# A change to a kernel

A Trainium2 kernel in Tile. Each change is traced through the code before it is run; then its result is given, and at the end why.

## The inputs

From the reference program:

~~~python
D_MODEL = 1024
BATCH = 1
SEQ = 512
DEPTH = 1
HEAD_DIM = 64
MIX_WIDTH = D_MODEL
FOX_WIDTH = MIX_WIDTH // 2
SB_WIDTH = MIX_WIDTH - FOX_WIDTH
N_FOX_HEADS = FOX_WIDTH // HEAD_DIM
N_SB_HEADS = SB_WIDTH // HEAD_DIM
IN_PROJ_WIDTH = 3 * FOX_WIDTH + 3 * SB_WIDTH + N_FOX_HEADS
Q_BLOCK = 128
N_MEM = 256
N_XATTN_HEADS = 4
XATTN_HEAD_DIM = D_MODEL // N_XATTN_HEADS
N_GROUPS = 4
EXPERTS_PER_GROUP = 4
N_EXPERTS = N_GROUPS * EXPERTS_PER_GROUP
TOP_K_IN_GROUP = 2
D_FF_EXPERT = D_MODEL // 4
EPS = 1e-6
kernel_name = "hymba_fox_stickbreak_hmoe_layer"
_drawn_inputs = setup_inputs
def setup_inputs(seed: int = 0) -> dict:
    key = jax.random.key(seed)
    ks = jax.random.split(key, 24)
    f32 = jnp.float32
    nrm = lambda k, shape, scale: jax.random.normal(k, shape, f32) * scale
    gain = lambda k, shape: 1.0 + 0.02 * jax.random.normal(k, shape, f32)
    L = DEPTH
    return {
        "x": jax.random.normal(ks[0], (BATCH, SEQ, D_MODEL), f32),
        "mem": jax.random.normal(ks[1], (BATCH, N_MEM, D_MODEL), f32),
        "norm_mix": gain(ks[2], (L, D_MODEL)),
        "w_in": nrm(ks[3], (L, D_MODEL, IN_PROJ_WIDTH), D_MODEL ** -0.5),
        "b_forget": 3.0 + 0.5 * jax.random.normal(ks[4], (L, N_FOX_HEADS), f32),
        "norm_fox_out": gain(ks[5], (L, FOX_WIDTH)),
        "norm_sb_out": gain(ks[6], (L, SB_WIDTH)),
        "w_out": nrm(ks[7], (L, MIX_WIDTH, D_MODEL), MIX_WIDTH ** -0.5),
        "norm_xattn": gain(ks[8], (L, D_MODEL)),
        "norm_mem": gain(ks[9], (L, D_MODEL)),
        "w_xq": nrm(ks[10], (L, D_MODEL, D_MODEL), D_MODEL ** -0.5),
        "w_xkv": nrm(ks[11], (L, D_MODEL, 2 * D_MODEL), D_MODEL ** -0.5),
        "w_xo": nrm(ks[12], (L, D_MODEL, D_MODEL), D_MODEL ** -0.5),
        "norm_ffn": gain(ks[13], (L, D_MODEL)),
        "w_router_group": nrm(ks[14], (L, D_MODEL, N_GROUPS), D_MODEL ** -0.5),
        "b_router_group": nrm(ks[15], (L, N_GROUPS), 0.01),
        "w_router_expert": nrm(ks[16], (L, D_MODEL, N_EXPERTS), D_MODEL ** -0.5),
        "b_router_expert": nrm(ks[17], (L, N_EXPERTS), 0.01),
        "w_exp_gate": nrm(ks[18], (L, N_EXPERTS, D_MODEL, D_FF_EXPERT), D_MODEL ** -0.5),
        "w_exp_up": nrm(ks[19], (L, N_EXPERTS, D_MODEL, D_FF_EXPERT), D_MODEL ** -0.5),
        "w_exp_down": nrm(ks[20], (L, N_EXPERTS, D_FF_EXPERT, D_MODEL), D_FF_EXPERT ** -0.5),
        "norm_final": gain(ks[21], (D_MODEL,)),
    }
def setup_inputs(seed=0):
    import zlib
    import numpy as np
    out = dict(_drawn_inputs(seed))
    spreads = {}
    factors = {'norm_fox_out': 3.122,
     'norm_sb_out': 3.081,
     'norm_xattn': 8.0,
     'norm_mem': 8.0,
     'norm_ffn': 2.87,
     'b_router_group': 64.0,
     'b_router_expert': 6.866,
     'norm_final': 7.56}
    for name, (base, spread) in spreads.items():
        noise = np.random.default_rng([zlib.crc32(name.encode()), seed]).standard_normal(out[name].shape)
        drawn = base * np.exp(spread * noise) if base else spread * noise
        out[name] = __import__('jax').numpy.asarray(drawn.astype(out[name].dtype))
    for name, factor in factors.items():
        out[name] = (out[name] * factor).astype(out[name].dtype)
    return out
~~~

## The kernel

This version passes the check below. Parts that the changes do not touch are left out, as marked.

~~~python
import itertools
from contextlib import ExitStack
import numpy as np
import concourse.bass as bass
import concourse.tile as tile
from concourse import mybir
from concourse.bass import ds
from concourse.masks import make_identity
F32 = mybir.dt.float32
F32R = mybir.dt.float32r
BF = mybir.dt.bfloat16
I32 = mybir.dt.int32
AF = mybir.ActivationFunctionType
OP = mybir.AluOpType
AX = mybir.AxisListType
PSUM = bass.MemoryType.PSUM
DRAM = bass.MemoryType.DRAM
S = 512
D = 1024
NT = 4
KT = 8
M = 256
HD = 64
NH = 8
XH = 4
NE = 16
FF = 256
CAP = 128
EPS = 1e-6
NEG = -1e30
LATE = NE - 2
def layer(ctx, tc, a, out, dbg=None):
# ... lines 33 to 41 left out
    def pool(c, name, bufs=1, space=None, side=None):
        kw = dict(name=name, bufs=bufs, reuse_waits="tile")
        if space is not None:
            kw["space"] = space
        if side is not None:
            kw["side"] = side
        return c.enter_context(tc.tile_pool(**kw))
# ... lines 49 to 53 left out
    W = {}
    def ring(**kinds):
        for kind, ps in kinds.items():
            W[kind] = itertools.cycle([(p, n) for p, n in ps for _ in range(n)])
    def wtile(kind, shape, dt):
        p, n = next(W[kind])
        return p.tile([128] + shape, dt, name=kind, bufs=n)
    def wload(src, shape):
        raw = wtile("w", shape, F32)
        o = 0
        for s in src:
            n = s.shape[-1]
            nc.sync.dma_start(raw[:, :, o:o + n], s)
            o += n
        return raw
    def wsplit(raw, shape):
        h = wtile("wh", shape, F32R)
        l = wtile("wl", shape, F32R)
        nc.scalar.copy(h, raw)
        nc.vector.tensor_sub(l, raw, h)
        return h, l
    def wget(src, shape):
        return wsplit(wload([src], shape), shape)
    def kmaj(w, cols):
        return w[:, cols].rearrange("(k p) c -> p k c", p=128)
    def rstd_of(ss, width):
        v = small.tile([128, 1], F32, name="rv")
        y = small.tile([128, 1], F32, name="ry")
        t = small.tile([128, 1], F32, name="rt")
        r = small.tile([128, 1], F32, name="rr")
        nc.scalar.activation(y, ss, AF.Ln, bias=eps, scale=1.0 / width)
        nc.scalar.activation(y, y, AF.Exp, scale=-0.5)
        nc.vector.tensor_scalar(v, ss, -0.5 / width, -0.5 * EPS, op0=OP.mult, op1=OP.add)
        nc.vector.scalar_tensor_tensor(t, y, y, v, op0=OP.mult, op1=OP.mult)
        nc.vector.scalar_tensor_tensor(r, t, 1.5, y, op0=OP.add, op1=OP.mult)
        return r
    def rms(wk, src, gain, dst, width):
        junk = wk.tile([128, D], BF, name="junk", bufs=1)
        ss = small.tile([128, 1], F32, name="ss")
        nc.scalar.activation(junk[:, :width], src, AF.Square, accum_out=ss)
        r = rstd_of(ss, width)
        nc.vector.scalar_tensor_tensor(dst, src, r, gain, op0=OP.mult, op1=OP.mult)
    def gain_bc(p, vec, width, bufs):
        g = p.tile([128, width], F32, name="gain", bufs=bufs)
        nc.gpsimd.dma_start(g, vec.partition_broadcast(128))
        return g
    def to_fm(ps, src, dh, dl, off, nk=8, k0=0):
        for half in range(nk // 4):
            pt = next(ps) if hasattr(ps, "__next__") else ps.tile([128, 4, 128], F32, name="tr")
            for j in range(4):
                k = half * 4 + j
                nc.tensor.transpose(pt[:, j, :], src[:, k * 128:(k + 1) * 128], ident)
            sl = (slice(None), slice(k0 + half * 4, k0 + half * 4 + 4), slice(off, off + 128))
            last = (nc.scalar.copy(dh[sl], pt), nc.vector.tensor_sub(dl[sl], pt, dh[sl]))
        return last
    def mm3(o, lhs, rhs, start, stop):
        (lh, ll), (rh, rl) = lhs, rhs
        nc.tensor.matmul(o, lh, rh, start=start, stop=False)
        nc.tensor.matmul(o, lh, rl, start=False, stop=False)
        nc.tensor.matmul(o, ll, rh, start=False, stop=stop)
    nc.scalar.preload_act_table_set("natural_log_exp_and_others")
    ident = consts.tile([128, 128], F32, name="ident")
    make_identity(nc, ident)
    eps = consts.tile([128, 1], F32, name="eps")
    nc.vector.memset(eps, EPS)
    identb = consts.tile([128, 128], BF, name="identb")
    nc.vector.tensor_copy(identb, ident)
    def affine(t, pattern, op, fill, base, cm):
        nc.gpsimd.affine_select(out=t, in_=t, pattern=pattern, compare_op=op,
                                fill=fill, base=base, channel_multiplier=cm)
    mark("ph1const")
    HO = hop.tile([128, NT, D], F32, name="HO")
# ... lines 126 to 130 left out
    negc = pc.tile([128, 128], BF, name="negc")
    nc.gpsimd.memset(negc, 0.0)
    affine(negc, [[1, 128]], OP.is_ge, NEG, 0, -1)
    negs = pc.tile([128, 128], BF, name="negs")
    nc.gpsimd.memset(negs, 0.0)
    affine(negs, [[1, 128]], OP.is_gt, NEG, 0, -1)
    tuneg = pc.tile([128, 512], F32, name="tuneg")
    nc.gpsimd.memset(tuneg, -1.0)
    affine(tuneg[:, 384:], [[-1, 128]], OP.is_ge, 0.0, 0, 1)
    one2 = pc.tile([2, S], F32, name="one2")
    nc.gpsimd.memset(one2, 1.0)
    vp = pool(c1, "vp", side="right")
    V = vp.tile([128, NT, D], F32, name="V")
    ps1 = ExitStack()
    pj = pool(ps1, "pj", bufs=2, space=PSUM)
    trp = pool(ps1, "trp", bufs=1, space=PSUM)
    zp = pool(ps1, "zp", bufs=1, space=PSUM)
    lgp = pool(ps1, "lgp", bufs=1, space=PSUM)
# ... lines 149 to 151 left out
    mh = mp.tile([128, KT, M], F32R, name="mh")
    ml = mp.tile([128, KT, M], F32R, name="ml")
    cu = ExitStack()
    up = pool(cu, "up", side="left")
    uh = up.tile([128, KT, S], F32R, name="uh")
    ul = up.tile([128, KT, S], F32R, name="ul")
    def three():
        while True:
            for p, n in ((trp, "tr"), (lgp, "lg"), (op_, "o4")):
                yield p.tile([128, 4, 128], F32, name=n)
    mark("norm")
    crow = pc.tile([64, S], F32R, name="crow")
    def forget(ff):
        fe = nw.tile([128, NT, 8], F32, name="fe", bufs=1)
# ... lines 166 to 168 left out
        lf = nw.tile([128, NT, 64], F32, name="lf", bufs=1)
# ... lines 170 to 172 left out
        cps = zp.tile([64, S], F32, name="Z", bufs=3)
# ... lines 174 to 176 left out
        ctmp = nw.tile([64, S], F32R, name="ctmp", bufs=1)
# ... lines 178 to 180 left out
    def v_load(g, c, only=None):
        lo = g * 1536 + 1024 + c * 256
        extra = g == 0 and c == 0
        raws = []
        for kh in (range(2) if only is None else (only,)):
            rows = w_in[kh * 512:(kh + 1) * 512, :].rearrange("(k p) c -> p k c", p=128)
            srcs = [rows[:, :, lo:lo + 256]] + ([rows[:, :, 3072:3080]] if extra else [])
            raws.append(wload(srcs, [4, 264 if extra else 256]))
        return raws
    def v_split(raws):
        return [wsplit(raw, list(raw.shape[1:])) for raw in raws]
    def v_tile(g, c, ws, t, ff=None):
        n = 264 if ff else 256
        tl = slice(t * 128, (t + 1) * 128)
        vps = pj.tile([128, n], F32, name="pj")
        for k in range(KT):
            h, l = ws[k // 4]
            mm3(vps, (uh[:, k, tl], ul[:, k, tl]), (h[:, k % 4, :], l[:, k % 4, :]),
                k == 0, k == KT - 1)
        nc.scalar.copy(V[:, t, g * 512 + c * 256:g * 512 + c * 256 + 256], vps[:, 0:256])
        if ff:
            nc.vector.tensor_add(ff[0][:, t, :], vps[:, 256:264], ff[1])
    def v_proj(g, c):
        extra = g == 0 and c == 0
        raws = v_load(g, c)
        with ExitStack() as after:
            for r in (done if extra else ()):
                after.enter_context(tc.issue_after(r.ins))
            ws = v_split(raws)
        if extra:
            bf = nw.tile([128, 8], F32, name="bf", bufs=1)
            nc.gpsimd.dma_start(bf, a["b_forget"][0].partition_broadcast(128))
            ff = nw.tile([128, NT, 8], F32, name="ff", bufs=1)
        for t in range(NT):
            v_tile(g, c, ws, t, (ff, bf) if extra else None)
        if extra:
            forget(ff)
    def qk_proj(g, p):
        res = []
        for which in range(2):
            lo = g * 1536 + which * 512 + p * 128
            h, l = wget(kmaj(w_in, slice(lo, lo + 128)), [KT, 128])
            ps = pj.tile([128, S], F32, name="pj")
            for k in range(KT):
                mm3(ps, (h[:, k, :], l[:, k, :]), (uh[:, k, :], ul[:, k, :]), k == 0, k == KT - 1)
            th = qk.tile([128, S], F32R, name="th", bufs=2)
            tl = qk.tile([128, S], F32R, name="tl", bufs=2)
            if which == 0:
                nc.scalar.activation(th, ps, AF.Copy, scale=0.125)
                nc.vector.scalar_tensor_tensor(tl, ps, 0.125, th, op0=OP.mult, op1=OP.subtract)
            else:
                nc.scalar.copy(th, ps)
                nc.vector.tensor_sub(tl, ps, th)
# ... lines 234 to 236 left out
        for hh in range(2):
            P = slice(hh * 64, hh * 64 + 64)
            QQ = qk.tile([128, S], F32R, name="QQ", bufs=6)
            KH = qk.tile([128, S], F32R, name="KH", bufs=6)
            parts = [(QQ, 0, qh[P, :]), (QQ, 64, ql[P, :]), (KH, 0, kh[P, :]), (KH, 64, kh[P, :])]
            if g:
                KL = qk.tile([128, S], F32R, name="KL", bufs=3)
                parts += [(KL, 0, kl[P, :]), (KL, 64, kl[P, :])]
                heads.append(((QQ, QQ), (KH, KL)))
            else:
                h = 2 * p + hh
                QX = qk.tile([66, S], F32R, name="QX", bufs=3)
                KX = qk.tile([66, S], F32R, name="KX", bufs=3)
# ... lines 250 to 252 left out
            for dst, o, src in parts:
                n = src.shape[0]
                src = src if src.dtype == F32 else src.bitcast(F32)
                nc.sync.dma_start(dst[o:o + n, :].bitcast(F32), src)
        return heads
    def av(o, i, pT, vcol):
        for s in range(i, NT):
            nc.tensor.matmul(o, pT[:, s - i, :], V[:, s, vcol:vcol + HD], start=s == i, stop=s == NT - 1)
    def transposed(p, w, copy):
        pt = trp.tile([128, NT, 128], F32, name="tr")
        for s in range(w // 128):
            nc.tensor.transpose(pt[:, s, :], p[:, s * 128:(s + 1) * 128], ident)
        pT = wk.tile([128, NT, 128], F32, name="pT", bufs=3)
        copy(pT[:, :w // 128, :], pt[:, :w // 128, :])
        return pT
    def fox_head(h, ops):
        Q, K = ops
        for i in range(NT):
# ... lines 271 to 273 left out
            lg = lgp.tile([128, S], F32, name="lg")
# ... lines 275 to 277 left out
            nm = small.tile([128, 1], F32, name="nm")
            nc.vector.reduce_max(nm, lg[:, :w], axis=AX.X, negate=True)
            p = wk.tile([128, S], F32, name="p", bufs=2)
            sm = small.tile([128, 1], F32, name="sm")
            nc.scalar.activation(p[:, :w], lg[:, :w], AF.Exp, bias=nm, scale=1.0, accum_out=sm)
            rs = small.tile([128, 1], F32, name="rs")
            nc.vector.reciprocal(rs, sm)
            pT = transposed(p, w, nc.vector.tensor_copy)
            o4 = op_.tile([128, HD], F32, name="o4")
            av(o4, i, pT, h * HD)
            nc.scalar.activation(HO[:, i, h * HD:(h + 1) * HD], o4, AF.Copy, scale=rs)
    def exp(o, src):
        nc.scalar.activation(o, src, AF.Exp)
    def sb_head(h, ops):
        Q, K = ops
        o4 = op_.tile([128, NT, HD], F32, name="o4")
        for blocks in ((0,), (1, 3), (2,)):
            z = zp.tile([128, 512], F32, name="Z", bufs=3)
# ... lines 296 to 305 left out
            e = wk.tile([128, 512], F32, name="sa", bufs=6)
# ... lines 307 to 310 left out
            c = wk.tile([128, 512], F32, name="sa", bufs=6)
# ... lines 312 to 325 left out
    g_mix = nw.tile([128, D], F32, name="gain", bufs=2)
# ... lines 327 to 332 left out
    for t in range(NT):
        if t:
            rms(nw, xts[t], g_mix, xts[t], D)
        else:
            junk = nw.tile([128, D], BF, name="junk", bufs=1)
            sh = small.tile([128, 2], F32, name="ssf")
            ss = small.tile([128, 1], F32, name="ss")
# ... lines 340 to 360 left out
    g_mem = nw.tile([128, D], F32, name="gain", bufs=2)
    nc.sync.dma_start(g_mem, a["norm_mem"][0].partition_broadcast(128))
    for t in range(2):
        xt = nw.tile([128, D], F32, name="mt", bufs=2)
# ... lines 365 to 389 left out
    kh_ = kmp.tile([128, KT, M], F32R, name="kmh")
    kl_ = kmp.tile([128, KT, M], F32R, name="kml")
    vm = kmp.tile([128, 2, D], F32, name="vm")
    for j2 in range(4):
        kps = pj.tile([128, 2, M], F32, name="pj")
# ... lines 395 to 403 left out
    def xv_weights(c):
        lo = D + c * 256
        return [wget(w_xkv[kh * 512:(kh + 1) * 512, lo:lo + 256].rearrange("(k p) c -> p k c", p=128), [4, 256])
                for kh in range(2)]
    def xv_proj(c, ws, ps, nm):
        vps = ps.tile([128, 2, 256], F32, name=nm)
        for t in range(2):
            tl = slice(t * 128, (t + 1) * 128)
            for k in range(KT):
                h, l = ws[k // 4]
                mm3(vps[:, t, :], (mh[:, k, tl], ml[:, k, tl]),
                    (h[:, k % 4, :], l[:, k % 4, :]), k == 0, k == KT - 1)
        nc.scalar.copy(vm[:, :, c * 256:(c + 1) * 256], vps)
# ... lines 417 to 422 left out
    pj = pool(ps2, "pj2", bufs=2, space=PSUM)
    trp = pool(ps2, "trp2", bufs=2, space=PSUM)
    lgp = pool(ps2, "lgp2", bufs=2, space=PSUM)
    wp2 = pool(cw, "wp2", side="right")
# ... lines 427 to 431 left out
    def fm_pair(p):
        return (p.tile([128, KT, S], F32R, name="fmh", bufs=1),
                p.tile([128, KT, S], F32R, name="fml", bufs=1))
    def token_major_proj(lhs, w, finish, then, ahead=None):
        lh, ll = lhs
        def unit(nh, kc):
            cs = slice(nh * 512, nh * 512 + 512)
            return wget(w[kc * 256:(kc + 1) * 256, cs].rearrange("(k p) c -> p k c", p=128), [2, 512])
        def mms(ps, t, kc, hl):
            h, l = hl
            tl = slice(t * 128, (t + 1) * 128)
            for kk in range(2):
                k = kc * 2 + kk
                mm3(ps, (lh[:, k, tl], ll[:, k, tl]), (h[:, kk, :], l[:, kk, :]), k == 0, k == KT - 1)
        pss = [pj.tile([128, 512], F32, name="pj" + "ab"[t % 2]) for t in range(NT)]
# ... lines 447 to 455 left out
        for t in range(NT):
            ps = pj.tile([128, 512], F32, name="pja")
# ... lines 458 to 463 left out
    g_mx = nw.tile([128, D], F32, name="gain", bufs=1)
    nc.gpsimd.dma_start(g_mx[:, 0:512], a["norm_fox_out"][0].partition_broadcast(128))
    nc.gpsimd.dma_start(g_mx[:, 512:1024], a["norm_sb_out"][0].partition_broadcast(128))
    for t in range(NT):
        u = fma.tile([128, D], F32, name="u", bufs=2)
        rms(nw, HO[:, t, 0:512], g_mx[:, 0:512], u[:, 0:512], 512)
        rms(nw, HO[:, t, 512:1024], g_mx[:, 512:1024], u[:, 512:1024], 512)
        to_fm(trp, u, mx[0], mx[1], t * 128)
    xv_proj(1, ws, lgp, "lg")
    def add_x(t, cs, ps):
        xr = fma.tile([128, 512], F32, name="xr", bufs=2)
        nc.sync.dma_start(xr, x2[t * 128:(t + 1) * 128, cs])
        nc.vector.tensor_add(HO[:, t, cs], ps, xr)
    ux = fm_pair(fmb)
    g_xa = gain_bc(nw, a["norm_xattn"][0], D, 1)
    def norm_xattn(t):
        u = fma.tile([128, D], F32, name="u", bufs=2)
        rms(nw, HO[:, t, :], g_xa, u, D)
        to_fm(trp, u, ux[0], ux[1], t * 128)
    mark("outproj")
    token_major_proj(mx, w_out, add_x, norm_xattn)
# ... lines 485 to 490 left out
    def look(h2, t):
        tl = slice(t * 128, (t + 1) * 128)
        lg = lgp.tile([128, 2, M], F32, name="lg")
# ... lines 494 to 498 left out
        nm = small.tile([128, 2], F32, name="nm2")
        nc.vector.reduce_max(nm, lg, axis=AX.X, negate=True)
        p = fma.tile([128, 2, M], F32, name="xp", bufs=2)
        sm = small.tile([128, 2], F32, name="sm2")
# ... lines 503 to 505 left out
        rs = small.tile([128, 2], F32, name="rs2")
# ... lines 507 to 509 left out
    def gathered(h2, t, p):
        tl = slice(t * 128, (t + 1) * 128)
        pt = trp.tile([128, 2, 2, 128], F32, name="tr")
# ... lines 513 to 515 left out
        pT = fma.tile([128, 2, 2, 128], F32, name="xpT", bufs=2)
        nc.vector.tensor_copy(pT, pt)
        ops = trp.tile([128, 4, 128], F32, name="tr")
# ... lines 519 to 529 left out
    for j in range(KT):
# ... lines 531 to 533 left out
        ps = pj.tile([128, S], F32, name="pj" + "ab"[j % 2])
# ... lines 535 to 549 left out
    NPRE = NEP + 3
    def esplit(raw, n):
        return wsplit(raw, [2, 512] if n % 6 < 4 else [1, D])
    def eslot(n, shape, dt):
        r = n % (NPRE + NEP2)
        p, bufs = (ep, NEP) if r < NEP else (wp, 3) if r < NPRE else (ep2[0], NEP2)
        return p.tile([128] + shape, dt, name="w", bufs=bufs)
    spare = iter(range(6 * NE, 12 * NE))
    def etile(shape, dt=F32):
        return eslot(next(spare), shape, dt)
    def eunit(n):
        e, u = divmod(n, 6)
        if u < 4:
# ... lines 563 to 565 left out
            shape = [2, 512]
        else:
            src = [a["w_exp_down"][0, e][(u - 4) * 128:(u - 3) * 128, :].unsqueeze(1)]
            shape = [1, D]
# ... lines 570 to 577 left out
    T = dram.tile([S, D], F32, name="T")
    Y = dram.tile([LATE * CAP + 1, D], F32, name="Y")
    G = dram.tile([S, NE], F32, name="G")
    zero8 = rt.tile([128, 8], F32, name="zero8")
    nc.gpsimd.memset(zero8, 0.0)
    nc.gpsimd.dma_start(Y[LATE * CAP:, :].rearrange("o (p c) -> (o p) c", p=128), zero8)
    grow = nw.tile([KT, 128], F32, name="gain", bufs=1)
    nc.gpsimd.dma_start(grow, a["norm_ffn"][0].rearrange("(k p) -> k p", p=128))
    gps = lgp.tile([128, KT], F32, name="lg")
    nc.tensor.transpose(gps, grow, ident[0:KT, 0:KT])
    gT = rp.tile([128, KT], F32, name="gT")
    nc.vector.tensor_copy(gT, gps)
    wr = rt.tile([128, KT, 20], F32, name="wr")
# ... lines 591 to 593 left out
    wra = rt.tile([128, KT, 64], F32R, name="wra")
    wrb = rt.tile([128, KT, 64], F32R, name="wrb")
# ... lines 596 to 601 left out
    both = rt.tile([64, 20], F32, name="both")
# ... lines 603 to 605 left out
    br = rt.tile([128, 20], F32, name="br")
    nc.gpsimd.dma_start(br[:, 0:4], a["b_router_group"][0].partition_broadcast(128))
    nc.gpsimd.dma_start(br[:, 4:20], a["b_router_expert"][0].partition_broadcast(128))
    R = rp.tile([128, NT, 20], F32, name="R")
    def rtile(shape, name, dt=F32):
        return rp.tile([128] + shape, dt, name=name)
    before = rt.tile([128, 4, 2, 4], F32, name="before")
# ... lines 613 to 615 left out
    picks = rt.tile([128, 5, 4], F32, name="picks")
# ... lines 617 to 621 left out
    iop = rp.tile([128, CAP], BF, name="iop")
    nc.gpsimd.iota(iop, pattern=[[1, CAP]], base=1, channel_multiplier=0,
                   allow_small_or_imprecise_dtypes=True)
    tokc = rp.tile([128, NT, 2], BF, name="tokc")
# ... lines 626 to 636 left out
    A = rtile([NT, NE], "A", BF)
    posm = rtile([NT, NE], "posm")
    rps = lgp.tile([64, NT, 128], F32, name="lg")
    def router_half(t, half):
        cs = slice(half * 512, half * 512 + 512)
        th = rt.tile([128, 4, 128], F32R, name="tfh", bufs=2)
        tl = rt.tile([128, 4, 128], F32R, name="tfl", bufs=2)
        to_fm(trp, HO[:, t, cs], th, tl, 0, nk=4)
        junk = nw.tile([128, D], BF, name="junk", bufs=1)
        nc.scalar.activation(junk[:, 0:512], HO[:, t, cs], AF.Square, accum_out=ss2[:, t, half:half + 1])
# ... lines 647 to 652 left out
    pps = lgp.tile([128, NT + 1, NE], F32, name="lg")
    pick = rt.tile([128, NT, CAP], F32, name="pick")
    def small_tile(w, name):
        return small.tile([128, w], F32, name=name)
    def route(t):
        rT = rt.tile([64, 128], F32, name="rT", bufs=2)
        W["rT"] = nc.scalar.copy(rT, rps[:, t, :])
        ss = small_tile(1, "ss")
        nc.vector.tensor_add(ss, ss2[:, t, 0:1], ss2[:, t, 1:2])
        r = rstd_of(ss, D)
        pt = trp.tile([128, 20], F32, name="tr")
        nc.tensor.matmul(pt, rT, both, start=True, stop=True)
        nc.vector.scalar_tensor_tensor(R[:, t, :], pt, r, br, op0=OP.mult, op1=OP.add)
        x = R[:, t, :].rearrange("p (s j) -> p s j", s=5)
        xi = x.unsqueeze(3).to_broadcast([128, 5, 4, 4])
        xj = x.unsqueeze(2).to_broadcast([128, 5, 4, 4])
        beat = rt.tile([128, 5, 4, 2, 4], F32, name="beat", bufs=2)
# ... lines 670 to 675 left out
        q = rt.tile([128, 5, 4], F32, name="q", bufs=2)
# ... lines 677 to 685 left out
        u = rt.tile([128, D], F32, name="un", bufs=1)
        nc.vector.scalar_tensor_tensor(u, HO[:, t, :], r, g_ff, op0=OP.mult, op1=OP.mult)
        nc.sync.dma_start(T[t * 128:(t + 1) * 128, :], u)
        W["pick"] = nc.vector.tensor_scalar(pick[:, t, :], iop, posm[:, t, 0:1], r, op0=OP.is_equal, op1=OP.mult)
    def picked(t):
        for k in range(KT):
            nc.tensor.matmul(xs[k // 4][:, k % 4, :], HO[:, t, k * 128:(k + 1) * 128], pick[:, t, :],
                             start=t == 0 and k % 4 == 0, stop=t == NT - 1, skip_group_check=True)
    def add_h(t, cs, ps):
        nc.vector.tensor_add(HO[:, t, cs], ps, HO[:, t, cs])
        router_half(t, cs.start // 512)
    pre = []
    def ahead():
        pre.extend(eunit(n) for n in range(NEP))
# ... lines 700 to 702 left out
    xs = [pj.tile([128, 4, 128], F32, name="pjb") for _ in range(2)]
# ... lines 704 to 708 left out
    cnt = rp.tile([128, NE], F32, name="cnt")
    nc.vector.tensor_copy(cnt, pps[:, NT, :])
    def token_lists(psp, nm, lo, hi):
        cols = range(lo, hi)
        ips = psp.tile([128, len(cols), 5], F32, name=nm)
        for n, c in enumerate(cols):
            oh = rp.tile([128, NT, CAP], BF, name="oh", bufs=2)
            for t in range(NT):
                nc.vector.tensor_scalar(oh[:, t, :], iop, posm[:, t, c:c + 1], None, op0=OP.is_equal)
                rhs = tokc[:, t, :] if c < LATE else tokw[:, t, c - LATE, :]
                nc.tensor.matmul(ips[:, n, 0:rhs.shape[-1]], oh[:, t, :], rhs, start=t == 0,
                                 stop=t == NT - 1)
        s = rp.tile([128, len(cols)], F32, name="lists", bufs=2)
        nc.vector.reduce_sum(s, ips[:, :, 0:2], axis=AX.X)
        done = nc.vector.tensor_copy(idx[:, lo:hi], s)
        if lo >= LATE:
            n = slice(lo - LATE, lo - LATE + 1)
            nc.vector.tensor_scalar(lidx[:, n], s, 1.0, None, op0=OP.add)
            nc.vector.reduce_sum(lw[:, n], ips[:, :, 2:5], axis=AX.X)
        return done
    tokw = rp.tile([128, NT, NE - LATE, 5], BF, name="tokw")
    lidx = rp.tile([128, NE - LATE], F32, name="lidx")
    lw = rp.tile([128, NE - LATE], F32, name="lw")
    idx = rp.tile([128, NE], I32, name="idx")
    cnti = rp.tile([128, NE + 1], I32, name="cnti")
    slots, places = [], []
    w1 = rp.tile([128, NT], F32, name="w1")
    w2 = rp.tile([128, NT], F32, name="w2")
    oh1 = rtile([NT, NE], "oh1")
    oh2 = rtile([NT, NE], "oh2")
    def gate_weights():
        gm = rtile([NT], "gm")
        nc.vector.reduce_max(gm, R[:, :, 0:4], axis=AX.X)
        nc.vector.scalar_tensor_tensor(oh1, rank[:, :, 1:5, :].rearrange("p t g e -> p t (g e)"), 0.0, A,
                                       op0=OP.is_equal, op1=OP.mult)
        ge = rtile([NT, 4], "ge")
        nc.vector.tensor_sub(ge, R[:, :, 0:4], gm.unsqueeze(2).to_broadcast([128, NT, 4]))
        nc.scalar.activation(ge, ge, AF.Exp)
        gs = rtile([NT], "gs")
        nc.vector.reduce_sum(gs, ge, axis=AX.X)
        gv = rtile([NT], "gv")
        nc.vector.reciprocal(gv, gs)
        nc.vector.tensor_sub(oh2, A, oh1)
        dm = rtile([NT], "dm")
        dl = rtile([NT, NE], "dl")
        nc.vector.tensor_sub(dl, oh2, oh1)
        nc.vector.tensor_mul(dl, dl, R[:, :, 4:20])
        nc.vector.reduce_sum(dm, dl, axis=AX.X)
        nc.scalar.activation(dm, dm, AF.Exp)
        dn = rtile([NT], "dn")
        nc.vector.tensor_scalar(dn, dm, 1.0, None, op0=OP.add)
        nc.vector.reciprocal(dn, dn)
        nc.vector.tensor_mul(w1, gv, dn)
        nc.vector.tensor_mul(w2, w1, dm)
        gate = [rtile([NT, NE], f"gate{n}") for n in range(2)]
        for x, oh, w in ((gate[0], oh1, w1), (gate[1], oh2, w2)):
            nc.vector.tensor_mul(x, oh, w.unsqueeze(2).to_broadcast([128, NT, NE]))
        nc.vector.tensor_add(gate[0], gate[0], gate[1])
        nc.sync.dma_start(G.rearrange("(t p) e -> p t e", p=128), gate[0])
        for n in range(NE - LATE):
            nc.vector.tensor_copy(tokw[:, :, n, 0:2], tokc)
        lt = gate[0][:, :, LATE:]
        for n in range(2, 5):
            nc.vector.tensor_copy(tokw[:, :, :, n], lt)
            if n < 4:
                nc.vector.tensor_sub(gate[1][:, :, LATE:], lt, tokw[:, :, :, n])
                lt = gate[1][:, :, LATE:]
    def slot_numbers():
        for n, oh in enumerate((oh1, oh2)):
            sl = rtile([NT, NE], "sl")
            pv = rtile([NT], f"pv{n}")
            ev = rtile([NT], f"ev{n}")
            nc.vector.tensor_mul(sl, posm, oh)
            nc.vector.reduce_sum(pv, sl, axis=AX.X)
            nc.vector.tensor_scalar(pv, pv, -1.0, None, op0=OP.add)
            nc.vector.tensor_mul(sl, oh, ebase.unsqueeze(1).to_broadcast([128, NT, NE]))
            nc.vector.reduce_sum(ev, sl, axis=AX.X)
            ok = rtile([NT], f"ok{n}")
            nc.vector.tensor_scalar(ok, pv, float(CAP), None, op0=OP.is_lt)
            nc.vector.scalar_tensor_tensor(ok, ev, float(LATE * CAP), ok, op0=OP.is_lt, op1=OP.mult)
            sf = rtile([NT], f"sf{n}")
            nc.vector.tensor_add(sf, pv, ev)
            nc.vector.scalar_tensor_tensor(sf, sf, float(-LATE * CAP), ok, op0=OP.add, op1=OP.mult)
            nc.vector.tensor_scalar(sf, sf, float(LATE * CAP), None, op0=OP.add)
            si = rp.tile([128, NT], I32, name=f"slot{n}")
            nc.vector.tensor_copy(si, sf)
            slots.append(si)
            places.append((pv, ev))
        cmax = rp.tile([128, 1], F32, name="cmax")
        nc.vector.reduce_max(cmax, cnt, axis=AX.X)
        nc.vector.tensor_copy(cnti[:, 0:NE], cnt)
        nc.vector.tensor_copy(cnti[:, NE:NE + 1], cmax)
    mark("lists")
    token_lists(lgp, "lg", 0, 1)
    c2.close()
    c3 = ExitStack()
    ep2[0] = pool(c3, "ep2", side="right")
    xp = pool(c3, "xp", side="right")
    def xtiles():
        return [xp.tile([128, KT, 128], F32R, name=n, bufs=2) for n in ("xh", "xl")]
    x = xtiles()
    xf = xp.tile([128, KT, 128], F32, name="y", bufs=2)
    for half in range(2):
        ks = slice(half * 4, half * 4 + 4)
        nc.vector.tensor_mul(xf[:, ks, :], xs[half], gT[:, ks].unsqueeze(2).to_broadcast([128, 4, 128]))
        nc.scalar.copy(x[0][:, ks, :], xf[:, ks, :])
        W["xl"] = nc.vector.tensor_sub(x[1][:, ks, :], xf[:, ks, :], x[0][:, ks, :])
    ps2.close()
    def overflow():
        Y2 = dram.tile([NE * 3 * CAP, D], F32, name="Y2")
        P2 = dram.tile([NE * 128, NT], F32, name="P2")
        wg = a["w_exp_gate"][0].rearrange("e d f -> (e d) f")
        wu = a["w_exp_up"][0].rearrange("e d f -> (e d) f")
        wd = a["w_exp_down"][0].rearrange("e f d -> (e f) d")
        most = nc.values_load(cnti[0:1, NE:NE + 1], min_val=0, max_val=S)
        with tc.If(most > CAP), ExitStack() as co:
            xo = pool(co, "xo", side="right")
            ps = pool(co, "ops", bufs=2, space=PSUM)
            zero = xo.tile([128, D], F32, name="zero")
            nc.vector.memset(zero, 0.0)
            oslots, ow = [], []
            for n, ((pv, ev), w) in enumerate(zip(places, (w1, w2))):
                wo = xo.tile([128, NT], F32, name=f"wo{n}")
                nc.vector.scalar_tensor_tensor(wo, pv, float(CAP), w, op0=OP.is_ge, op1=OP.mult)
                of = xo.tile([128, NT], F32, name=f"of{n}")
                nc.vector.tensor_scalar(of, pv, -float(CAP), 0.0, op0=OP.add, op1=OP.max)
                nc.vector.scalar_tensor_tensor(of, ev, 3.0, of, op0=OP.mult, op1=OP.add)
                oi = xo.tile([128, NT], I32, name=f"oslot{n}")
                nc.vector.tensor_copy(oi, of)
                oslots.append(oi)
                ow.append(wo)
            for e in range(NE):
                nc.sync.dma_start(P2[e * 128:(e + 1) * 128, :], posm[:, :, e])
            with tc.For_i(0, NE, 1) as e:
                pe = xo.tile([128, NT], F32, name="pe")
                nc.sync.dma_start(pe, P2[ds(e * 128, 128), :])
                for r in range(3):
                    n_e = nc.values_load(cnti[0:1, ds(e, 1)], min_val=0, max_val=S)
                    rows = Y2[ds(e * 3 * CAP + r * CAP, CAP), :]
                    with tc.If(n_e > CAP * (r + 1)) as more:
                        ior = xo.tile([128, CAP], F32, name="ior")
                        nc.vector.tensor_scalar(ior, iop, float(CAP * (r + 1)), None, op0=OP.add)
                        ips = ps.tile([128, 2], F32, name="ips", bufs=1)
                        for t in range(NT):
                            oh = xo.tile([128, CAP], BF, name="ooh", bufs=2)
                            nc.vector.tensor_scalar(oh, ior, pe[:, t:t + 1], None, op0=OP.is_equal)
                            nc.tensor.matmul(ips, oh, tokc[:, t, :], start=t == 0, stop=t == NT - 1)
                        sl = xo.tile([128, 1], F32, name="osl")
                        nc.vector.reduce_sum(sl, ips, axis=AX.X)
                        oidx = xo.tile([128, 1], I32, name="oidx")
                        nc.vector.tensor_copy(oidx, sl)
                        xe = xo.tile([128, D], F32, name="oxe")
                        nc.gpsimd.indirect_dma_start(
                            out=xe, out_offset=None, in_=T[:, :],
                            in_offset=bass.IndirectOffsetOnAxis(ap=oidx[:, :1], axis=0))
                        xT = xo.tile([128, KT, 128], F32, name="oxT")
                        for half in range(2):
                            pt = ps.tile([128, 4, 128], F32, name="opt")
                            for j in range(4):
                                k = half * 4 + j
                                nc.tensor.transpose(pt[:, j, :], xe[:, k * 128:(k + 1) * 128], ident)
                            nc.scalar.copy(xT[:, half * 4:half * 4 + 4, :], pt)
                        gu = ps.tile([128, 2 * FF], F32, name="ogu", bufs=1)
                        for c in range(4):
                            w = xo.tile([128, 2, 2 * FF], F32, name="ow", bufs=1)
                            for o, src in ((0, wg), (FF, wu)):
                                nc.sync.dma_start(w[:, :, o:o + FF],
                                                  src[ds(e * D + c * 256, 256), :].rearrange(
                                                      "(k p) f -> p k f", p=128))
                            for kk in range(2):
                                k = c * 2 + kk
                                nc.tensor.matmul(gu, xT[:, k, :], w[:, kk, :], start=k == 0,
                                                 stop=k == KT - 1)
                        sg = xo.tile([128, FF], F32, name="osg")
                        nc.scalar.activation(sg, gu[:, 0:FF], AF.Silu)
                        nc.vector.tensor_mul(sg, gu[:, FF:2 * FF], sg)
                        pt = ps.tile([128, 4, 128], F32, name="opt")
                        for f in range(2):
                            nc.tensor.transpose(pt[:, f, :], sg[:, f * 128:(f + 1) * 128], ident)
                        hT = xo.tile([128, 2, 128], F32, name="ohT")
                        nc.scalar.copy(hT, pt[:, 0:2, :])
                        wdt = xo.tile([128, 2, D], F32, name="owd")
                        nc.sync.dma_start(wdt, wd[ds(e * FF, FF), :].rearrange(
                            "(f p) d -> p f d", p=128))
                        y = xo.tile([128, D], F32, name="oy")
                        for nh in range(2):
                            cs = slice(nh * 512, nh * 512 + 512)
                            dp = ps.tile([128, 512], F32, name="odn")
                            for f in range(2):
                                nc.tensor.matmul(dp, hT[:, f, :], wdt[:, f, cs], start=f == 0,
                                                 stop=f == 1)
                            nc.scalar.copy(y[:, cs], dp)
                        nc.sync.dma_start(rows, y)
                    with more.Else():
                        nc.sync.dma_start(rows, zero)
            for t in range(NT):
                for n in range(2):
                    g = xo.tile([128, D], F32, name="oxe")
                    nc.gpsimd.indirect_dma_start(
                        out=g, out_offset=None, in_=Y2[:, :],
                        in_offset=bass.IndirectOffsetOnAxis(ap=oslots[n][:, t:t + 1], axis=0))
                    nc.vector.scalar_tensor_tensor(HO[:, t, :], g, ow[n][:, t:t + 1], HO[:, t, :],
                                                   op0=OP.mult, op1=OP.add)
            g_fin = gain_bc(xo, a["norm_final"], D, 1)
            for t in range(NT):
                ot = xo.tile([128, D], F32, name="oxe")
                rms(xo, HO[:, t, :], g_fin, ot, D)
                nc.sync.dma_start(out[t * 128:(t + 1) * 128, :], ot)
    xes = {}
    def gather(e):
        xe = xp.tile([128, D], F32, name="xe", bufs=3)
        nc.gpsimd.indirect_dma_start(out=xe, out_offset=None, in_=T[:, :],
                                     in_offset=bass.IndirectOffsetOnAxis(ap=idx[:, e:e + 1], axis=0))
        xes[e] = xe
    mark("experts")
    ps3 = ExitStack()
    gup = pool(ps3, "gup", bufs=2, space=PSUM)
    trp = pool(ps3, "trp3", bufs=2, space=PSUM)
    dnp = pool(ps3, "dnp", bufs=4, space=PSUM)
    raws, ylate = {}, []
    sws = {}
    def slot_weights(e):
        sw = xp.tile([128, NE], F32, name="sw", bufs=3)
        nc.gpsimd.indirect_dma_start(out=sw, out_offset=None, in_=G[:, :],
                                     in_offset=bass.IndirectOffsetOnAxis(ap=idx[:, e:e + 1], axis=0))
        sws[e] = sw[:, e:e + 1]
    def head(e):
        for n in range(6 * e, 6 * e + 6):
            raws[n] = pre[n] if n < NPRE else eunit(n)
        if e == 0:
            return
        x = xtiles()
        to_fm(trp, xes[e], *x, 0)
        if e + 2 < NE:
            gather(e + 2)
        if e < LATE - 1:
            slot_weights(e + 1)
        return x
    def gate_up(e, x):
        xh, xl = x
        gu = gup.tile([128, 2 * FF], F32, name="gu")
        for c in range(4):
            n = 6 * e + c
            with ExitStack() as after:
                for r in gates.get(n, ()):
                    after.enter_context(tc.issue_after(r.ins))
                h, l = esplit(raws[n], n)
            for kk in range(2):
                k = c * 2 + kk
                mm3(gu, (xh[:, k, :], xl[:, k, :]), (h[:, kk, :], l[:, kk, :]), k == 0, k == KT - 1)
        return gu
    head(0)
    gates = {n: (W["rT"], W["pick" if n < 1 else "xl"]) for n in range(4)}
    token_lists(trp, "tr", 1, 4)
    gather(1)
    gather(2)
    gate_weights()
    slot_weights(0)
    slot_weights(1)
    for e in range(NE):
        xn = head(e + 1) if e + 1 < NE else None
        gu = gate_up(e, x)
        x = xn
        if e + 4 < NE:
            token_lists(trp, "tr", e + 4, e + 5)
        if e == 2:
            slot_numbers()
        sg = xp.tile([128, FF], F32, name="sg", bufs=1)
        silu = nc.scalar.activation(sg, gu[:, 0:FF], AF.Silu)
        hid = xp.tile([128, FF], F32, name="hid", bufs=1)
        nc.vector.tensor_mul(hid, gu[:, FF:2 * FF], sg)
        pt = trp.tile([128, 4, 128], F32, name="tr")
        for f in range(2):
            nc.tensor.transpose(pt[:, f, :], hid[:, f * 128:(f + 1) * 128], ident)
        hh = xp.tile([128, 128], F32R, name="hh", bufs=2)
        hl = xp.tile([128, 128], F32R, name="hl", bufs=2)
        hf = xp.tile([128, 128], F32, name="hf", bufs=2)
        nc.scalar.copy(hh, pt[:, 0, :])
        nc.vector.tensor_copy(hf, pt[:, 1, :])
        nc.vector.tensor_sub(hl, pt[:, 0, :], hh)
        n = 6 * e + 4
        dh, dl = esplit(raws[n], n)
        late = e >= LATE
        if late:
            y = [etile([2, 512], F32R) for _ in range(2)]
            ylate.append(y)
        else:
            y = xp.tile([128, D], F32, name="y", bufs=2)
        for nh in range(2):
            cs = slice(nh * 512, nh * 512 + 512)
            dp = dnp.tile([128, 512], F32, name="dn")
            mm3(dp, (hh, hl), (dh[:, 0, cs], dl[:, 0, cs]), True, False)
            nc.tensor.matmul(dp, hf, raws[n + 1][:, 0, cs], start=False, stop=True)
            if late:
                w = lw[:, e - LATE:e - LATE + 1]
                nc.scalar.activation(y[0][:, nh, :], dp, AF.Copy, scale=w)
                nc.vector.scalar_tensor_tensor(y[1][:, nh, :], dp, w, y[0][:, nh, :],
                                               op0=OP.mult, op1=OP.subtract)
            else:
                nc.scalar.activation(y[:, cs], dp, AF.Copy, scale=sws[e])
        if not late:
            nc.sync.dma_start(Y[e * CAP:(e + 1) * CAP, :], y)
        if e == LATE:
            for n in range(2):
                for t in range(NT):
                    nc.gpsimd.indirect_dma_start(
                        out=HO[:, t, :], out_offset=None, in_=Y[:, :],
                        in_offset=bass.IndirectOffsetOnAxis(ap=slots[n][:, t:t + 1], axis=0),
                        compute_op=OP.add)
    with tc.issue_after(silu.ins):
        nc.scalar.preload_act_table_set("natural_log_exp_and_others")
    mark("combine")
    g_fin = etile([D])
    nc.gpsimd.dma_start(g_fin, a["norm_final"].partition_broadcast(128))
    P = etile([NE - LATE, NT, 128], F32R)
    for n in range(NE - LATE):
        for t in range(NT):
            nc.vector.tensor_scalar(P[:, n, t, :], iop, float(t * 128), lidx[:, n:n + 1],
                                    op0=OP.add, op1=OP.is_equal)
    junk = etile([2, 512], F32)
    for t in range(NT):
        ss = small.tile([128, 2], F32, name="ssf")
        for nh in range(2):
            cs = slice(nh * 512, nh * 512 + 512)
            cp = dnp.tile([128, 512], F32, name="dn")
            for n in range(NE - LATE):
                for part in range(2):
                    nc.tensor.matmul(cp, P[:, n, t, :], ylate[n][part][:, nh, :],
                                     start=n == 0 and part == 0, stop=n == 1 and part == 1)
            nc.vector.tensor_add(HO[:, t, cs], cp, HO[:, t, cs])
            nc.scalar.activation(junk[:, nh, :], HO[:, t, cs], AF.Square, accum_out=ss[:, nh:nh + 1])
        st = small.tile([128, 1], F32, name="ss")
        nc.vector.tensor_add(st, ss[:, 0:1], ss[:, 1:2])
        r = rstd_of(st, D)
        ot = etile([2, 512])
        for nh in range(2):
            cs = slice(nh * 512, nh * 512 + 512)
            nc.vector.scalar_tensor_tensor(ot[:, nh, :], HO[:, t, cs], r, g_fin[:, cs],
                                           op0=OP.mult, op1=OP.mult)
            nc.sync.dma_start(out[t * 128:(t + 1) * 128, cs], ot[:, nh, :])
    c3.close()
    cw.close()
    ps3.close()
    overflow()
_INS = ["x", "mem", "norm_mix", "w_in", "b_forget", "norm_fox_out", "norm_sb_out", "w_out",
        "norm_xattn", "norm_mem", "w_xq", "w_xkv", "w_xo", "norm_ffn", "w_router_group",
        "b_router_group", "w_router_expert", "b_router_expert", "w_exp_gate", "w_exp_up",
        "w_exp_down", "norm_final"]
def kernel(**inputs):
    import concourse.bacc as _bacc
    from concourse.bass_utils import run_bass_kernel_spmd as _run
    nc = _bacc.Bacc("TRN2", target_bir_lowering=False, num_devices=1)
    arrays, aps = {}, {}
    for name in _INS:
        arr = np.ascontiguousarray(inputs[name][:, ::-1] if name == "x" else inputs[name])
        arrays[f"in_{name}_dram"] = arr
        aps[name] = nc.dram_tensor(f"in_{name}_dram", arr.shape, mybir.dt.from_np(arr.dtype),
                                   kind="ExternalInput").ap()
    o = nc.dram_tensor("out_0_dram", (1, S, D), F32, kind="ExternalOutput").ap()
    with tile.TileContext(nc) as tc, ExitStack() as ctx:
        layer(ctx, tc, aps, o[0])
    r = _run(nc, [arrays], core_ids=[0])
    return np.ascontiguousarray(r.results[0]["out_0_dram"][:, ::-1])
~~~

## The check

Each version is built for the chip and then run in the instruction-level simulator with its race detector on. The run must end, and the outputs must be finite and agree with the reference within bounds. A version can fail by a data race, a semaphore race, a deadlock, NaN or inf, wrong values, a read of memory that it has not written, or a refusal by the build. The simulator fills memory that was never written with NaN and refuses most reads of bytes that still belong to an earlier tile. Tile gives a tile its slot at its first write; tiles of one tag take their slots in the order in which the code first writes them, while other ready work may be reordered; a deadlock over slots is found when the kernel is built.

## Change 1, to the kernel above

~~~diff
--- before.py
+++ after.py
@@ -958,16 +958,20 @@
                 mm3(gu, (xh[:, k, :], xl[:, k, :]), (h[:, kk, :], l[:, kk, :]), k == 0, k == KT - 1)
         return gu
     head(0)
-    gates = {n: (W["rT"], W["pick" if n < 1 else "xl"]) for n in range(4)}
-    token_lists(trp, "tr", 1, 4)
+    gates = {n: (W["rT"], W["pick" if n < 4 else "xl"]) for n in range(4)}
+    token_lists(trp, "tr", 1, 2)
     gather(1)
-    gather(2)
-    gate_weights()
-    slot_weights(0)
-    slot_weights(1)
     for e in range(NE):
+        if e == 0:
+            gu = gate_up(e, x)
+            token_lists(trp, "tr", 2, 4)
+            gather(2)
+            gate_weights()
+            slot_weights(0)
+            slot_weights(1)
         xn = head(e + 1) if e + 1 < NE else None
-        gu = gate_up(e, x)
+        if e:
+            gu = gate_up(e, x)
         x = xn
         if e + 4 < NE:
             token_lists(trp, "tr", e + 4, e + 5)
~~~

### Trace

1. The hunk, line by line.
   - `gates`: units 0 to 3 now all carry `W["rT"]` and `W["pick"]`; units 1 to 3 carried `W["xl"]` before.
   - `token_lists(trp, "tr", 1, 4)` becomes `(1, 2)` before the loop and `(2, 4)` at e == 0. This touches tags `tr`, `oh` and `lists`, and columns 1 to 3 of `idx`.
   - `gather(2)`, `gate_weights()`, `slot_weights(0)` and `slot_weights(1)` move into the loop at e == 0, after `gate_up(0, x)`.
   - `gate_up(0)` now stands before `head(1)`; for e ≥ 1 the order head, then gate_up, stays.

2. Gates. `for r in gates.get(n, ())` enters `tc.issue_after(r.ins)`, and then `esplit(raws[n], n)` traces one ACT copy and one DVE subtract. `W["rT"]` is the last ACT copy from `route`, and `W["pick"]` the last DVE write of `pick[:, t, :]`. Both are traced long before `gate_up(0)`, so each edge points backwards in the code and no cycle forms. The expression `"pick" if n < 4` is true for n = 0..3, and the key `"pick"` is written by the printed part of `route`.

3. Did the edge to `xl` protect data? The split reads `raws[n]` and writes a fresh `wh` and `wl` tile. The edge was an issue order on DVE only, without a semaphore. The read of the raw after its DMA and the reuse of the `wh`/`wl` slots follow from the tile accesses themselves. The matmuls that read `xl[:, k, :]` depend on the subtract that wrote their half, through the tile `x[1]`. Nothing that reads or writes `x[1]` used the gate.

4. Can an earlier split block the work that frees its slot? Splits 1 to 3 may now be placed on ACT and DVE before `nc.scalar.copy(x[0]...)` and the `xl` subtract. If the ring had fewer than four `wh` slots, split 3 would need the slot of split 0, which `gate_up(0)`'s matmuls free, and those need `xl`. The ring sizes are in lines left out. A slot passes on only after its last reader has its place in the order, and that reader depends on the `xl` subtract of its half. So split 3 would come behind that subtract by that dependency, not in front of it. First writes of `wh` and `wl` keep the same code order: units 0 to 3, then unit 4 by `esplit(raws[n], n)` in the loop. No cycle is visible.

5. The raws of units 0 to 3. `raws[n] = pre[n] if n < NPRE else eunit(n)` runs in `head(0)`, which still precedes the loop. With `NPRE = NEP + 3`, units 0 to 2 are certainly prefetched, and unit 3 too for any NEP ≥ 1. `eunit` is partly left out, but its calls keep their order. For expert 1, `head(1)` sets `raws[n]` for units 6 to 11 after `gate_up(0)` has read units 0 to 3.

6. `x` at e == 0. `x = xtiles()` and the loop that fills both halves stand before `ps2.close()`. `gate_up(0, x)` reads this pair. Then `xn = head(1)` takes the second buffer of `xh` and `xl` (bufs=2), and `x = xn` hands it to trip 1. On trip 1, `if e:` holds, so `gu = gate_up(1, x)` runs after `head(2)`, whose pair takes over the slots of expert 0 once its matmuls are done. On trip 15, `xn` is None and `gate_up(15, x)` uses the pair from `head(15)`. On trip 0 `gu` is assigned once, and the silu reads that one.

7. Index columns before their gathers. `token_lists(lgp, "lg", 0, 1)` writes `idx[:, 0:1]`. `(1, 2)` writes column 1, then `gather(1)` reads it. At e == 0, `(2, 4)` writes columns 2 and 3, then `gather(2)` reads column 2. `head(1)` runs `to_fm(trp, xes[1], ...)`, then `gather(3)`, reading column 3, already written. Then it runs `slot_weights(2)`, reading column 2. On trip 0, `token_lists(trp, "tr", 4, 5)` precedes `head(2)`, which gathers 4. So every column has its writer ahead of its reader.

8. `G` and the weights. `slot_weights(0)` gathers from `G`, which `gate_weights` stores by `nc.sync.dma_start(G.rearrange(...), gate[0])`; the store still comes first in the code. A DMA that reads another's bytes must wait for the completion semaphore, as the Trainium skill's page "DMA: Bandwidth & Descriptors" says. The DRAM tile `G` gives that dependency. `sws[0]` is first used by `scale=sws[e]` at the end of trip 0, after the block. `sw` has three buffers: 0, 1 and 2 occupy them, and 3 comes in `head(2)` after trip 0 read `sws[0]`.

9. Does anything before `gate_up(0)` need results of `gate_weights`? The matmuls read only `x` and the splits. `slot_numbers` at e == 2 reads `oh1`, `oh2`, and `places` is later joined with `w1`, `w2`; all are written on trip 0. Outside `gate_weights`, `tokw` is read only for c ≥ LATE = 14, which `token_lists(…, 14, 15)` reaches at e = 10.

10. PSUM. The three pools take 2 + 2 + 4 = 8 banks, as before. The `tr` sequence is lists 1, lists 2–3, two transposes of `head(1)`, lists 4, then `pt`; each is read out before the next-but-one needs its slot. The new tile `[128, 2, 5]` is smaller than `[128, 4, 128]`. Within it, the column n = 0 group ends at t = 3 before n = 1 starts, so the second `start` clears bits of a finished group only; "PSUM — Partial Sum Buffer" in the Trainium skill says bits clear, not data. `reduce_sum` reads `ips[:, :, 0:2]`, both columns written. `gu` is open while no other group uses its own bank, so interleaved list matmuls do no harm.

11. Shapes and space. `lists` needs at most two columns where it needed three; `oh` is unchanged. The copy `idx[:, 2:4]` from `s` of two columns matches. No new tile name appears, so there is no space growth.

12. Other queues. `xe` has three buffers: gathers 1, 2 and 3 fill them without waiting. Gather 4 waits for `xes[1]`'s transposes in `head(1)`, traced earlier. `Exp` in `gate_weights` still precedes the first `Silu` in the code.

13. Weighing. The operands and the arithmetic stay the same; only the trace order and three gates moved. The riskiest new access is `gather(3)` in `head(1)` reading column 3, closed by `token_lists(trp, "tr", 2, 4)` standing before `xn = head(e + 1)`. What is left is the slot question of step 4 with unprinted ring sizes, for which no cycle was found. The forecast is that the version will pass.

Verdict before the run: it passes the check (chance of passing: 86 in 100).

### Result

The version passed the check.

## Why change 1 passed

A near version read memory that it had not written, or went out of bounds:

~~~text
RuntimeError: Attempt to read data for sbuf tensor idx_5201 (id: 835) accessed memory that's uninitialized
~~~

From that version to this one:

~~~diff
--- before.py
+++ after.py
@@ -963,8 +963,6 @@
     gather(1)
     for e in range(NE):
-        xn = head(e + 1) if e + 1 < NE else None
-        gu = gate_up(e, x)
-        x = xn
         if e == 0:
+            gu = gate_up(e, x)
             token_lists(trp, "tr", 2, 4)
             gather(2)
@@ -972,4 +970,8 @@
             slot_weights(0)
             slot_weights(1)
+        xn = head(e + 1) if e + 1 < NE else None
+        if e:
+            gu = gate_up(e, x)
+        x = xn
         if e + 4 < NE:
             token_lists(trp, "tr", e + 4, e + 5)
~~~

The place most easily broken is the index column that `head(1)` consumes. With e = 1, `if e + 2 < NE: gather(e + 2)` issues `gather(3)`, whose offset is `idx[:, 3:4]`. That column is written only by `token_lists`, through `nc.vector.tensor_copy(idx[:, lo:hi], s)`. The change cuts the call before the loop to columns 1 to 1 and leaves columns 2 and 3 to `token_lists(trp, "tr", 2, 4)` inside `if e == 0:`. What keeps this right is that `xn = head(e + 1) if e + 1 < NE else None` stands after that block.

The near version had that `head` line first in the loop body. On trip 0 it gathered with column 3, and asked `slot_weights(2)` for column 2, before any write to either. Tile orders a read behind writes already traced, so a later writer gives no protection. The message names `idx_5201` as uninitialized, which fits; it does not name the instruction, so `gather(3)` is the likely reader, as the first in code order. There, `slot_weights(2)` also preceded `gate_weights()`, the writer of `G`; no message reports that. The deciding rule comes from the code's order and the message.

On a chip. No chip run of this version is shown, and a pass in the simulator leaves that open.

The trace in hindsight. The forecast was right. Step 7 decided it: column 3 is written by `(2, 4)` ahead of `head(1)`, and step 13 named that same access as the riskiest.

Step 4 rested on ring sizes in left-out lines, and step 5 partly on `eunit`. The pass settles the doubt about a slot deadlock for this build.

To carry over. When a block that fills index columns is split and partly moved into a loop, list for each column its writer and its first reader, including readers inside a helper that works on a later trip's columns, as `head(e + 1)` does with `gather(e + 2)`.
